# A change to a kernel

A Trainium2 kernel in raw Bass. Each change is traced through the code before it is run; then its result is given, and at the end why.

## The inputs

From the reference program:

~~~python
D_MODEL = 2048
BATCH = 1
SEQ = 512
DEPTH = 2
EPS = 1e-6
GLA_HEADS = 4
GLA_DK = D_MODEL // 16
GLA_DV = D_MODEL // 8
GLA_LOWRANK = 16
GLA_TAU = 16.0
GLA_CHUNK = 64
FOX_HEADS = 8
FOX_DH = D_MODEL // 16
FOX_W = FOX_HEADS * FOX_DH
FOX_BLOCK = 128
S5_WIDTH = D_MODEL
S5_GROUP_CH = 16
S5_GROUPS = S5_WIDTH // S5_GROUP_CH
S5_STATE = 64
N_EVEN = (DEPTH + 1) // 2
N_ODD = DEPTH // 2
AB_SIZES = (GLA_HEADS * GLA_DK, GLA_HEADS * GLA_DK, GLA_HEADS * GLA_DV, GLA_LOWRANK, GLA_HEADS * GLA_DV,
            FOX_W, FOX_W, FOX_W, FOX_HEADS, FOX_W)
AB_IN = sum(AB_SIZES)
MIX_W = GLA_HEADS * GLA_DV + FOX_W
NORM_EPS = 1e-6
BLOCK = 128
LRU_WIDTH = 1024
LRU_BLOCKS = 8
LRU_BLOCK_DIM = LRU_WIDTH // LRU_BLOCKS
CONV_WIDTH = 4
LRU_C = 8.0
SWA_Q_HEADS = 16
SWA_KV_HEADS = 2
SWA_HEAD_DIM = 64
SWA_GROUP = SWA_Q_HEADS // SWA_KV_HEADS
SWA_WIDTH = SWA_Q_HEADS * SWA_HEAD_DIM
SWA_KV_WIDTH = SWA_KV_HEADS * SWA_HEAD_DIM
WINDOW = 128
EVEN_IN = sum(EVEN_SPLITS)
MLA_V = 128
def setup_inputs(seed=0):
    out = dict(first_inputs(seed))
    for name, value in second_inputs(seed + 1).items():
        if name != "x":
            out[name + "_2"] = value
    return out
def setup_inputs(seed=0):
    import zlib
    import numpy as np
    out = dict(_drawn_inputs(seed))
    spreads = {}
    factors = {'ab_norm_g': 5.398,
     'gla_alpha_b': 8.0,
     'gla_head_g': 8.0,
     'fox_f_b': 4.986,
     'c_norm_g': 8.0,
     's5_lambda_re': 64.0,
     's5_lambda_im': 35.216,
     's5_log_step': 36.8,
     's5_b_re': 49.52,
     's5_b_im': 49.832,
     's5_c_re': 49.848,
     's5_c_im': 49.424,
     'glu_b': 8.0,
     'final_norm_g': 4.814,
     'l0_gate_x_b_2': 24.819,
     'l0_gate_a_b_2': 38.659,
     'l0_sinks_2': 8.0,
     'l1_q_norm_2': 8.0,
     'l1_kv_norm_2': 8.0,
     'l1_lambda_q1_2': 8.0,
     'l1_lambda_q2_2': 3.821,
     'l1_subln_2': 29.61}
    for name, (base, spread) in spreads.items():
        noise = np.random.default_rng([zlib.crc32(name.encode()), seed]).standard_normal(out[name].shape)
        drawn = base * np.exp(spread * noise) if base else spread * noise
        out[name] = __import__('jax').numpy.asarray(drawn.astype(out[name].dtype))
    for name, factor in factors.items():
        out[name] = (out[name] * factor).astype(out[name].dtype)
    return out
~~~

## The kernel

This version passes the check below. Parts that the changes do not touch are left out, as marked.

~~~python
from contextlib import ExitStack
import concourse.bass as bass
from concourse import mybir
F32 = mybir.dt.float32
F32R = mybir.dt.float32r
I32 = mybir.dt.int32
ALU = mybir.AluOpType
ACT = mybir.ActivationFunctionType
AX = mybir.AxisListType
P = 128
L = 512
NTOK = L // P
D = 2048
KT = D // P
BLK = 512
MT = BLK // P
PK = 2
RING = 4
AHEAD = 3
EPS = 1e-6
NEG = -1e30
LOWEST = -3e38
GH, GDK, GDV, GRANK, GTAU = 4, 128, 256, 16, 16.0
FH, FD = 8, 128
SG, SC, SP_, ST = 128, 16, 64, 8
SK = L // ST
SPAIR = 8
SSL = SG // (2 * SPAIR)
RB, CW, LRU_C = 8, 4, 8.0
WH, WD, WKV = 16, 64, 2
MH, MNOPE, MROPE, MQR, MKVR = 8, 128, 64, 768, 512
DH, DQK = 8, 64
LAMBDA_INIT = 0.8 - 0.6 * 2.718281828459045 ** -0.3
# ... lines 34 to 40 stand in the diff
ZT_ROWS = 20608
ZN = dict(v=0, fv=1024, u=2048, wv=4096, dv=4224, mv=5248)
ZN_COLS = 6272
class Region:
    def __init__(self, w, kts, c0, blocks, width, form, evac, dst=None, d0=0, arg=None):
        self.w, self.kts, self.c0, self.blocks, self.width = w, kts, c0, blocks, width
# ... lines 47 to 52 stand in the diff
    def cols(self):
        return L if self.form == "T" else self.width
class Attention:
    def __init__(self, *, buf, tiles, heads, comps, dv, scale, key_tiles, products, bias, bias_ready, pool_work, value,
                 kt0, loads, values, units0, jobs0, tiles0, in0, mix, first_wait, sink=None, lam=None, gain=None):
        self.buf, self.tiles, self.heads, self.comps, self.dv, self.scale = buf, tiles, heads, comps, dv, scale
        self.key_tiles, self.products, self.bias, self.bias_ready = key_tiles, products, bias, bias_ready
        self.pool_work, self.value, self.kt0 = pool_work, value, kt0
        self.mix, self.loads, self.values, self.first_wait, self.sink, self.lam, self.gain = mix, loads, values, first_wait, sink, lam, gain
        self.units0, self.jobs0, self.tiles0, self.in0 = units0, jobs0, tiles0, in0
        self.per = heads * NTOK
        self.jobs = tiles * self.per
        self.units = self.jobs * comps
        self.steps = self.jobs + 4
def count_regions(regions):
    piece, bank, stage = 0, [0] * MT, [0] * MT
    for r in regions:
        r.piece0, r.bank0, r.stage0 = piece, list(bank), list(stage)
        piece += r.blocks * r.pieces
        for m in range(r.banks):
            bank[m] += r.blocks
            if r.dst is not None:
                stage[m] += r.blocks
    return piece
VECTORS = dict(
    ab_norm_g=("ab_norm_g", 0, D), c_norm_g=("c_norm_g", 0, D), final_norm_g=("final_norm_g", None, D),
    norm_a=("norm_gains_2", 0, D), norm_b=("norm_gains_2", 1, D), last_g=("final_norm_gain_2", None, D),
    alpha_b=("gla_alpha_b", 0, GH * GDK), head_g=("gla_head_g", 0, GH * GDV), glu_b=("glu_b", 0, D),
    kv_norm=("l1_kv_norm_2", None, MKVR),
    conv_b=("l0_conv_b_2", None, RB * P), lam=("l0_lru_lambda_2", None, RB * P),
    q_norm=("l1_q_norm_2", None, MQR), subln=("l1_subln_2", None, P),
    gx_b=("l0_gate_x_b_2", None, RB * P), ga_b=("l0_gate_a_b_2", None, RB * P),
    conv_w=("l0_conv_w_2", None, CW * RB * P), f_b=("fox_f_b", None, FH))
COL, NROWS = {}, 0
for _name, (_, _, _n) in VECTORS.items():
# ... lines 88 to 91 left out
NCOLS = NROWS + WH
def build(nc, inp, out):
    ctx = ExitStack()
    def sem(name):
        return ctx.enter_context(nc.semaphore(name))
    def dram(name, shape):
        return nc.dram_tensor(name, shape, F32, kind="Internal").ap()
    def sb(name, shape, dtype=F32):
        return ctx.enter_context(nc.sbuf_tensor(name, [P] + shape, dtype))
    def overlay(base, tensors):
        made = {}
        with ExitStack() as scope:
            if base:
                scope.enter_context(nc.sbuf_tensor(f"gap_{base}_{tensors[0][0]}", [P, base // 4], F32))
# ... lines 106 to 112 left out
    negc_dram = dram("negc_dram", (FH, L))
    raw = sb("raw", [RING, PK * BLK])
    whi = sb("whi", [RING, PK * BLK], F32R)
    wlo = sb("wlo", [RING, PK * BLK], F32R)
# ... lines 117 to 119 left out
    cols = sb("cols", [NCOLS])
# ... lines 121 to 125 left out
    rows = sb("rows", [2, P])
# ... lines 127 to 133 left out
    A = overlay(0, [("a_hi", [KT, L], F32R), ("a_lo", [KT, L], F32R)])
    B = overlay(HALF, [("b_hi", [KT, L], F32R), ("b_lo", [KT, L], F32R)])
# ... lines 136 to 138 left out
    AB_HI_LO = {"A": (A["a_hi"], A["a_lo"]), "B": (B["b_hi"], B["b_lo"])}
    X_OF = {"A": (XA["xa"], XA["xa_in"], XA["xa_sq"], XA["xa_n"]),
            "B": (XB["xb"], XB["xb_in"], XB["xb_sq"], XB["xb_n"])}
    pg = [ctx.enter_context(nc.psum_tensor(f"pg{m}", [P, L], F32)) for m in range(MT)]
# ... lines 143 to 145 left out
    raw_in = [sem(f"raw_in{s}") for s in range(RING)]
    hi_ready, lo_ready, w_used = sem("w_hi_ready"), sem("w_lo_ready"), sem("w_used")
# ... lines 148 to 151 left out
    sq_ready, acc_done = sem("squares_ready"), sem("squares_added")
    x_stored = sem("x_stored")
    rs_ready, sd_ready, rstd_ready = sem("square_sum_ready"), sem("deviation_ready"), sem("rstd_ready")
    xn_ready, nh_ready, h_ready = sem("normed_ready"), sem("normed_hi_ready"), sem("normed_lo_ready")
    act_seq, dve_seq = sem("act_seq"), sem("dve_seq")
    glu_in = [sem(f"glu_operands_in{n}") for n in range(2)]
    glu_mid, glu_done, glu_hi, glu_lo = sem("glu_gates"), sem("glu_products"), sem("glu_hi"), sem("glu_lo")
    counts = {}
    def col(name, n=0):
        return cols[:, COL[name] + n:COL[name] + n + 1]
    def serial(eng, s):
        def run(ins):
            counts[s.name] = counts.get(s.name, 0) + 1
            ins.then_inc(s, 1)
            eng.wait_ge(s, counts[s.name])
        return run
    barriers = {}
    def barrier(eng, who):
        barriers[who] = barriers.get(who, 0) + 1
        eng.drain().then_inc(bar, 1)
        eng.wait_ge(bar, 4 * barriers[who])
    def window(w):
        return lambda i, q, c0: w[q * PK * P:(q + 1) * PK * P, bass.ds(c0 + i * BLK, BLK)].rearrange(
            "(k p) n -> p k n", p=P)
    def to_zt(name, row=0):
        return lambda i, m, r: zt[bass.ds(ZT[name] + row + i * BLK + m * P, r.rows(m)), :]
    def to_zn(name):
        return lambda i, m, r: zn[m * P:(m + 1) * P, bass.ds(ZN[name] + i * BLK, r.width)]
    def T(w, c0, n, evac, dst):
        made = []
        if n // BLK:
            made.append(Region(window(w), KT, c0, n // BLK, BLK, "T", evac, to_zt(dst)))
        if n % BLK:
# ... lines 185 to 190 stand in the diff
        return [Region(window(w), KT, 0, D // BLK, BLK, "T", "resid")]
    def as3(name):
        return inp[name][0]
    wab, wc = as3("ab_w_in"), as3("c_w_in")
    w0, w1 = inp["l0_w_in_2"], inp["l1_w_in_2"]
    uq = inp["l1_w_uq_2"].rearrange("(k p) (h c) -> p k h c", p=P, h=MH)
    ukv = inp["l1_w_ukv_2"].rearrange("(k p) (h c) -> p k h c", p=P, h=MH)
# ... lines 198 to 204 stand in the diff
        ("B", resid(as3("ab_w_out"))),
        ("B", N(wc, 0, D, "u") + T(wc, D, D, "silu", "sgate")),
        ("A", [Region(window(as3("glu_w")), KT, 0, D // BLK, BLK, "T", "glu")]),
        ("B", resid(as3("c_w_out"))),
        ("B", T(w0, L0["x"], 1024, "copy", "rx")),
        ("B", T(w0, L0["q"], 1024, "copy", "wq") + T(w0, L0["k"], 128, "copy", "wkv") + N(w0, L0["v"], 128, "wv")),
        ("B", T(w0, L0["gate"], 1024, "silu", "rgate") + T(w0, L0["sgate"], 1024, "silu", "wgate")),
        ("A", resid(inp["l0_w_out_2"])),
        ("A", [Region(window(w1), KT, L1["cq"], 1, BLK, "T", "keep", None, 0, 0),
               Region(window(w1), KT, L1["cq"] + BLK, 1, MQR - BLK, "T", "keep", None, 0, 4),
               Region(window(w1), KT, L1["ckv"], 1, BLK, "T", "keep", None, 0, 6)]
         + T(w1, L1["kr"], MROPE, "copy", "kr")),
        ("A", T(w1, L1["dq"], 1024, "copy", "dq")),
        ("LQ", [Region(heads_of(uq, 4, 0, MNOPE), MQR // P, 0, 2, BLK, "T", "copy", to_zt("qn")),
                Region(heads_of(uq, 8, MNOPE, MROPE), MQR // P, 0, 1, BLK, "T", "copy", to_zt("qr"))]),
        ("LK", [Region(heads_of(ukv, 4, 0, MNOPE), MKVR // P, 0, 2, BLK, "T", "copy", to_zt("kn")),
                Region(heads_of(ukv, 4, MNOPE, P), MKVR // P, 0, 2, BLK, "N", "copy", to_zn("mv"))]),
        ("A", T(w1, L1["dk"], 1024, "copy", "dk") + N(w1, L1["dv"], 1024, "dv")),
        ("A", T(w1, L1["gate"], 1024, "silu", "mgate") + T(w1, L1["dgate"], 1024, "silu", "dgate")),
        ("B", resid(inp["l1_w_out_2"])),
    ]
    (GLA_IN, FOX_IN, AB_GATES, AB_OUT, C_IN, C_GLU, C_OUT, LRU_IN, SWA_IN, L0_GATES, L0_OUT, LATENT_IN, DIFF_Q, MLA_Q, MLA_KV,
     DIFF_KV, L1_GATES, L1_OUT) = range(len(PHASES))
    pieces_in_all = count_regions([r for _, rs in PHASES for r in rs])
    landed, at_slot = [], [0] * RING
    for _, rs in PHASES:
        for r in rs:
            if r.kts != KT:
                r.dmas = PK
            for n in range(r.piece0, r.piece0 + r.blocks * r.pieces):
                at_slot[n % RING] += 16 * r.dmas
                landed.append(at_slot[n % RING])
    def pieces_before(n):
        return PHASES[n][1][0].piece0
    def stores_by(n, m):
        return 16 * sum(r.blocks for _, rs in PHASES[:n + 1] for r in rs if m < r.banks and r.dst is not None)
    def wait_stored(eng, n):
        for m in range(MT):
            eng.wait_ge(stored[m], stores_by(n, m))
    def sp_loads(sp, r):
        for i in range(r.blocks):
            for q in range(r.pieces):
                n = r.piece0 + q + i * r.pieces
                slot = n % RING
                if r.evac == "glu" and i == 0 and q == AHEAD + RING:
                    s5_sp(sp)
# ... lines 251 to 273 stand in the diff
        else:
            eng.wait_ge(bank_ready[m], r.ready0[m] + 1 + i)
    ready = [0] * MT
    for _, rs in PHASES:
        for r in rs:
            r.ready0 = list(ready)
            for m in range(r.banks - 1):
                ready[m] += r.blocks
    def act_piece(act, r, i, q, extra):
        split_hi(act, r.piece0 + i * r.pieces + q + AHEAD)
        if q < r.pieces - 1:
            return
        if r.evac in ("copy", "silu"):
            for m in range(r.banks):
                bank_full(act, r, i, m)
                if r.stage0[m] + i > 0:
                    act.wait_ge(stored[m], 16 * r.stage0[m] + 16 * i)
                nc.scalar.activation(stage[:r.rows(m), m, :r.cols()], pg[m][:r.rows(m), :r.cols()],
                                     ACT.Copy if r.evac == "copy" else ACT.Silu).then_inc(evacd[m], 1)
        elif r.evac == "resid":
            x, _, sq, _ = X_OF["B" if extra["src"] == "A" else "A"]
            for m in range(r.banks):
                act.wait_ge(evacd[m], r.bank0[m] + 1 + i)
                if m >= 2 or i:
                    act.wait_ge(acc_done, extra["acc0"] + m - 1 + i * MT)
                nc.scalar.activation(sq[:, m % 2, :], x[:, i * MT + m, :], ACT.Square).then_inc(sq_ready, 1)
        elif r.evac == "glu":
            for m in range(r.banks):
                bank_full(act, r, i, m)
                if i:
                    act.wait_ge(glu_mid, MT * (i - 1) + m + 1)
                nc.scalar.activation(stage[:, m, :], pg[m][:, :], ACT.Sigmoid,
                                     bias=col("glu_b", MT * i + m)).then_inc(evacd[m], 1)
            for m in range(r.banks):
                n = MT * i + m
                act.wait_ge(glu_done, n + 1)
                nc.scalar.activation(B["b_hi"][:, n, :], G["glu_z"][:, n % 2, :], ACT.Copy).then_inc(glu_hi, 1)
    def dve_piece(dve, r, i, q, extra):
        split_lo(dve, r.piece0 + i * r.pieces + q + AHEAD)
        if q < r.pieces - 1:
            return
        if r.evac == "resid":
            x, xin, _, _ = X_OF["B" if extra["src"] == "A" else "A"]
            for m in range(r.banks):
                bank_full(dve, r, i, m)
                dve.wait_ge(xin_in[m], 16 * (extra["xin0"] + 1) + 16 * i)
                nc.vector.tensor_tensor(x[:, i * MT + m, :], xin[:, m, :], pg[m][:, :], ALU.add).then_inc(evacd[m], 1)
        elif r.evac == "keep":
            for m in range(r.banks):
                bank_full(dve, r, i, m)
                dve.wait_ge(x_stored, 16 * 4)
                nc.vector.tensor_copy(M["latent"][:, r.arg + m, :], pg[m][:, :]).then_inc(evacd[m], 1)
        elif r.evac == "glu":
            for m in range(r.banks):
                n = MT * i + m
                z, g = G["glu_z"][:, n % 2, :], G["glu_g"][:, n % 2, :]
                dve.wait_ge(evacd[m], r.bank0[m] + i + 1)
                dve.wait_ge(glu_in[n % 2], 8 * KT + 32 * (n // 2 + 1))
                nc.vector.tensor_tensor(g, stage[:, m, :], g, ALU.mult).then_inc(glu_mid, 1)
                dve.wait_ge(glu_mid, n + 1)
                nc.vector.tensor_tensor(z, z, g, ALU.mult).then_inc(glu_done, 1)
                dve.wait_ge(glu_hi, n + 1)
                nc.vector.tensor_tensor(B["b_lo"][:, n, :], z, B["b_hi"][:, n, :].bitcast(F32),
                                        ALU.subtract).then_inc(glu_lo, 1)
    def pe_piece(pe, r, i, q, extra):
        hi, lo = extra["hilo"]
        n = r.piece0 + q + i * r.pieces
        slot = n % RING
        pe.wait_ge(lo_ready, n + 1)
        for m in range(r.banks):
            if q == 0 and r.bank0[m] + i > 0:
                pe.wait_ge(evacd[m], r.bank0[m] + i)
            for k in range(PK):
                kt = q * PK + k
                if m == 0 and i == 0 and extra["ready"] is not None and r is extra["first"]:
                    pe.wait_ge(extra["ready"][0], extra["ready"][1] + kt + 1)
                for n_pass, (ws, hs) in enumerate(((whi, hi), (whi, lo), (wlo, hi))):
                    c = k * BLK
                    if r.form == "T":
                        lhsT = ws[:, slot, c + m * P:c + (m + 1) * P]
                        rhs = hs[:, kt, :]
                    else:
                        lhsT = hs[:, kt, m * P:(m + 1) * P]
                        rhs = ws[:, slot, c:c + r.width]
                    ins = nc.tensor.matmul(pg[m][:, :r.cols()], lhsT, rhs, start=(kt == 0 and n_pass == 0),
                                           stop=(kt == r.kts - 1 and n_pass == 2))
            if m == r.banks - 1:
                ins.then_inc(w_used, 1)
            elif q == r.pieces - 1:
                ins.then_inc(bank_ready[m], 1)
    def pool_piece(pool, r, i, q, extra):
        if r.evac == "resid" and q == 0:
            _, xin, _, _ = X_OF["B" if extra["src"] == "A" else "A"]
            if i == 0:
                pool.wait_ge(w_used, r.piece0)
            for m in range(r.banks):
                pool.wait_ge(evacd[m], r.bank0[m] + i)
                pool.dma_start(xin[:, m, :], extra["old"][(i * MT + m) * P:(i * MT + m + 1) * P, :]).then_inc(xin_in[m], 16)
        if r.evac == "glu" and q == 0:
            for m in range(r.banks):
                n = MT * i + m
                if n >= 2:
                    pool.wait_ge(glu_lo, n - 1)
                for name, src in (("glu_z", "z"), ("glu_g", "sgate")):
                    pool.dma_start(G[name][:, n % 2, :], zt[ZT[src] + n * P:ZT[src] + (n + 1) * P, :]).then_inc(glu_in[n % 2], 16)
        if q < r.pieces - 1:
            return
        if r.dst is not None:
            for m in range(r.banks):
                pool.wait_ge(evacd[m], r.bank0[m] + 1 + i)
                pool.dma_start(r.dst(i, m, r), stage[:r.rows(m), m, :r.cols()]).then_inc(stored[m], 16)
        elif r.evac == "resid":
            _, _, sq, _ = X_OF["B" if extra["src"] == "A" else "A"]
            for m in range(r.banks):
                pool.wait_ge(sq_ready, extra["acc0"] + m + 1 + i * MT)
                if m or i or extra["acc0"]:
                    pool.wait_ge(acc_done, extra["acc0"] + m + i * MT)
                if i == 0 and m == 0:
                    nc.gpsimd.tensor_copy(acc[:, :], sq[:, 0, :]).then_inc(acc_done, 1)
                else:
                    nc.gpsimd.tensor_tensor(acc[:, :], acc[:, :], sq[:, m % 2, :], ALU.add).then_inc(acc_done, 1)
    norms = {"n": 0}
    def squares_act(act, x, sq, base):
        for kt in range(KT):
# ... lines 398 to 403 left out
        for kt in range(KT):
# ... lines 405 to 424 left out
    def split_norm_dve(dve, x, xn, gain, hi, lo, j, done):
        def sub(kt):
            dve.wait_ge(nh_ready, done + kt + 1)
            nc.vector.tensor_tensor(lo[:, kt, :], xn[:, kt % 2, :], hi[:, kt, :].bitcast(F32),
                                    ALU.subtract).then_inc(h_ready, 1)
        for kt in range(KT):
# ... lines 431 to 437 left out
    def split_norm_act(act, xn, hi, j, done):
        for kt in range(KT):
            act.wait_ge(xn_ready, xn_after[j] + kt + 1)
            nc.scalar.activation(hi[:, kt, :], xn[:, kt % 2, :], ACT.Copy).then_inc(nh_ready, 1)
    def scale_x_dve(dve, x, gain, j):
        for kt in range(KT):
# ... lines 444 to 453 left out
    def turn_in_pe(pe):
        pe.wait_ge(ident_in, 16)
        pe.wait_ge(made, 1)
        for n in range(4 * NTOK + 2):
# ... lines 458 to 466 left out
            if n == VECTORS_AFTER:
                pe.wait_ge(consts_in, 16 * NCONST)
                for r in range(2):
                    w = min(NROWS - r * P, P)
                    ins = nc.tensor.transpose(pg[3][:, r * P:r * P + w], rows[:w, r, :], ident[:w, :w])
                ins.then_inc(cols_turned, 1)
            if n >= 2:
# ... lines 474 to 477 left out
                nc.tensor.matmul(pg[t][:, :], ones[:, :], XB["xb_sq"][:, n % 2, :], start=(c == 0),
# ... lines 479 to 490 left out
    def turn_in_dve(dve):
        run = serial(dve, dve_seq)
        def add_up(t):
            dve.wait_ge(rs_ready, 4 * (t + 1))
            a = acc[:, t * P:(t + 1) * P]
            run(nc.vector.tensor_copy(a, pg[t][:, :P]))
            for k in range(1, 4):
                ins = nc.vector.tensor_tensor(a, a, pg[t][:, k * P:(k + 1) * P], ALU.add)
                run(ins) if k < 3 else ins.then_inc(acc_done, KT // NTOK)
        for n in range(4 * NTOK):
# ... lines 501 to 504 left out
            if n == VECTORS_AFTER:
                dve.wait_ge(cols_turned, 1)
                nc.vector.tensor_copy(cols[:, :NROWS], pg[3][:, :NROWS]).then_inc(cols_ready, 1)
# ... lines 508 to 524 left out
    def turn_out_act(act, tok):
        for n in range(4 * NTOK):
# ... lines 527 to 530 left out
            nc.scalar.activation(tok[:, t % 2, 4 * c * P:4 * (c + 1) * P], pm[1 + n % 3][:, :], ACT.Copy).then_inc(yt_ev, 1)
# ... lines 532 to 540 left out
    def in_turn(steps):
        for _ in steps:
            pass
    def between(stage_steps, filler, count, pieces, lead=0):
# ... lines 545 to 548 left out
        for n, _ in enumerate(stage_steps):
            while done < pieces and (done - lead) * count < (n + 1) * (pieces - lead):
# ... lines 551 to 561 left out
        for kt in range(KT):
# ... lines 563 to 570 left out
    def mix_dve(dve, n, lo):
        def low(kt):
            dve.wait_ge(mix_hi, KT * n + kt + 1)
            nc.vector.tensor_tensor(lo[:, kt, :], EXM["mx_o"][:, kt % 3, :], mix_hi_of(n)[:, kt, :].bitcast(F32),
                                    ALU.subtract).then_inc(mix_lo, 1)
        for kt in range(KT):
# ... lines 577 to 585 left out
    def mix_hi_of(n):
        return (B["b_hi"], A["a_hi"], B["b_hi"])[n]
    def mix_act(act, n):
        for kt in range(KT):
# ... lines 590 to 593 left out
            nc.scalar.activation(mix_hi_of(n)[:, kt, :], EXM["mx_o"][:, kt % 3, :], ACT.Copy).then_inc(mix_hi, 1)
            yield
    def mix_pe(pe):
        for kt in range(KT):
# ... lines 598 to 616 left out
    ff_z, ff_t, ff_c, ff_one = (V0["g_ff"][:FH, m, :] for m in range(4))
    def forget_read(dve):
# ... lines 619 to 621 left out
        nc.vector.tensor_scalar(ff_z, ff_z, cols[:FH, COL["f_b"]:COL["f_b"] + 1], None, ALU.add).then_inc(ff_read, 1)
    def forget_sums(dve):
# ... lines 624 to 626 left out
        run(nc.vector.tensor_tensor(ff_z, ff_z, ff_t, ALU.subtract))
# ... lines 628 to 630 left out
    def gla_pool(pool):
# ... lines 632 to 634 left out
        pool.dma_start(EX0["g_lr"][:GRANK, :], zt[ZT["lr"]:ZT["lr"] + GRANK, :]).then_inc(shared_in, 16)
        pool.dma_start(EX0["g_up"][:GRANK, :], inp["gla_alpha_up"][0]).then_inc(shared_in, 16)
        pool.dma_start(EX0["g_masks"][:, :, :], inp["masks"].rearrange("p (l j) -> p l j", l=LEVELS)).then_inc(shared_in, 16)
        def load_head(h):
# ... lines 639 to 641 left out
            pool.dma_start(V0["g_q"][:, s, :], zt[ZT["q"] + h * P:ZT["q"] + (h + 1) * P, :]).then_inc(gla_in[s], 16)
            pool.dma_start(V0["g_k"][:, s, :], zt[ZT["k"] + h * P:ZT["k"] + (h + 1) * P, :]).then_inc(gla_in[s], 16)
# ... lines 644 to 648 left out
        for h in range(GH):
            s = h % 2
            for lv in range(1, LEVELS + 1):
# ... lines 652 to 661 left out
                if lv == 3 and h == 0:
                    pool.dma_start(ff_z, zt[ZT["ff"]:ZT["ff"] + FH, :]).then_inc(ff_in, 16)
# ... lines 664 to 674 left out
    def gla_pe(pe):
        def gate_logits(h):
# ... lines 677 to 680 left out
            nc.tensor.matmul(pm[0][:, :], EX0["g_up"][:GRANK, h * P:(h + 1) * P], EX0["g_lr"][:GRANK, :],
# ... lines 682 to 754 left out
    def gla_act(act):
        run = serial(act, act_seq)
        def gate_ln(h):
# ... lines 758 to 766 left out
            if forget:
                nc.scalar.activation(ff_t, ff_t, ACT.Ln, bias=onecol[:FH, 0:1]).then_inc(ff_ln, 1)
# ... lines 769 to 774 left out
        def copy_kt(h):
            act.wait_ge(gkt_ready, h + 1)
            nc.scalar.activation(V0["g_kt"][:, :, :], pm[1][:, :], ACT.Copy).then_inc(gktok_ready, 1)
# ... lines 778 to 813 left out
    def gla_dve(dve):
# ... lines 815 to 828 left out
        def log_decays(h):
# ... lines 830 to 837 left out
            tt(V0["g_kd"][:, :].rearrange("p (c t) -> p c t", t=P), b3, b3[:, :, P - 1:P].broadcast_to([P, NTOK, P]),
               ALU.subtract).then_inc(gdl_ready, 1)
# ... lines 840 to 846 left out
        def diff(h, lv):
# ... lines 848 to 853 left out
            tt(V0["g_e"][:, n % 2, :].rearrange("p (c t) -> p c t", t=2 * step), v,
               v[:, :, step - 1:step].broadcast_to([P, L // (2 * step), 2 * step]), ALU.subtract).then_inc(gd_ready, 1)
# ... lines 856 to 921 left out
    att = dict(
# ... lines 923 to 926 left out
    def head_rows(name):
        return lambda t: zt[ZT[name] + t * P:ZT[name] + (t + 1) * P, :]
    def place(a, j):
        return j // a.per, j // NTOK % a.heads, j % NTOK
    def att_pe(pe, a):
# ... lines 932 to 942 left out
        def turn(j):
            _, count = a.key_tiles(place(a, j)[2])
# ... lines 945 to 955 left out
        def pv(j):
# ... lines 957 to 962 left out
            rows = slice(h * a.dv, (h + 1) * a.dv)
            for b in range(count):
                ins = nc.tensor.matmul(pm[3][rows, qb * P:(qb + 1) * P], a.value(t, h, first + b),
# ... lines 966 to 982 left out
    def att_act(act, a):
        run = serial(act, act_seq)
        def exp(u):
            n = a.units0 + u
            t, h, _ = place(a, u // a.comps)
# ... lines 988 to 996 left out
        def copy(j):
            n = a.jobs0 + j
            _, count = a.key_tiles(place(a, j)[2])
# ... lines 1000 to 1002 left out
            nc.scalar.activation(a.buf["pt"][:, n % 2, :count * P], pm[2][:, :count * P],
                                 ACT.Copy).then_inc(att["copied"], 1)
        def take(t):
            act.wait_ge(att["pv"], a.jobs0 + (t + 1) * a.per)
            if a.gain is not None:
# ... lines 1008 to 1012 left out
                nc.scalar.activation(a.buf["raw"][:, t % 2, :], pm[3][:, :], ACT.Copy).then_inc(att["freed"], 1)
            else:
                if a.kt0 + t >= 2:
                    act.wait_ge(mix_out[t % 2], tile_stored(a.mix, a.kt0 + t - 2))
                nc.scalar.activation(a.buf["o"][:, t % 2, :], pm[3][:, :], ACT.Copy).then_inc(att["freed"], 1)
# ... lines 1018 to 1022 left out
        for j in range(a.steps):
# ... lines 1024 to 1028 left out
            if 2 <= j <= a.jobs + 1:
                copy(j - 2)
# ... lines 1031 to 1033 left out
    def att_dve(dve, a):
# ... lines 1035 to 1037 left out
        def maxes(u):
# ... lines 1039 to 1041 left out
            _, count = a.key_tiles(qb)
# ... lines 1043 to 1052 left out
        def norm(u):
            n = a.units0 + u
            _, count = a.key_tiles(place(a, u // a.comps)[2])
# ... lines 1056 to 1069 left out
        def gained(t):
# ... lines 1071 to 1076 left out
            vec.scalar_tensor_tensor(out=o, in0=a.buf["raw"][:, t % 2, :], scalar=a.gain, in1=rstd[:, :],
# ... lines 1078 to 1088 left out
    def att_pool(pool, a):
        def load_operands(t):
            if a.tiles0 + t >= 2:
                pool.wait_ge(att["nmax"], a.units0 + max(t - 1, 0) * a.per * a.comps)
            for dst, src in a.loads[0](t):
                pool.dma_start(dst, src).then_inc(att_in[t % 2], 16)
        def load_values(t):
            if a.tiles0 + t >= 2:
                pool.wait_ge(att["pv"], a.jobs0 + max(t - 1, 0) * a.per)
            for dst, src in a.values(t):
                pool.dma_start(dst, src).then_inc(att_in[t % 2], 16)
# ... lines 1100 to 1126 left out
    def fox_loads(t):
        s = t % 2
        rows = lambda name: zt[ZT[name] + t * P:ZT[name] + (t + 1) * P, :]
        return [(V1["f_nc"][:, s, :], negc_dram[t:t + 1, :].broadcast_to([P, L])),
                (V1["f_q"][:, s, :], rows("fq")), (V1["f_k"][:, s, :], rows("fk"))]
# ... lines 1132 to 1139 left out
    def fox_bias_pool(pool, t):
        pool.wait_ge(att_in[t % 2], 64 * (t // 2) + 48)
        for qb in range(NTOK):
            at = qb * (qb + 1) // 2 * P
            ins = nc.gpsimd.tensor_tensor(V1["f_bias"][:, t % 2, at:at + (qb + 1) * P], V1["f_nc"][:, t % 2, :(qb + 1) * P],
                                          wide[:, (NTOK - 1 - qb) * P:], ALU.add)
            ins.then_inc(fb_ready, 1)
    FOX = Attention(
        buf=dict(p=V1["f_p"], pt=V1["f_pt"], o=V1["f_o"], small=V1["f_small"]), tiles=FH, heads=1, comps=1, dv=FD,
# ... lines 1149 to 1163 left out
    def lru_pool(pool):
# ... lines 1165 to 1169 left out
        def load(n):
# ... lines 1171 to 1174 left out
            pool.dma_start(V2["r_x"][:, s, CW - 1:], zt[ZT["rx"] + n * P:ZT["rx"] + (n + 1) * P, :]).then_inc(ru_in[s], 16)
# ... lines 1176 to 1196 left out
    def lru_act(act):
        sp = V2["r_sp"]
        run = serial(act, act_seq)
        act.wait_ge(ru_e, 3)
        run(nc.scalar.activation(sp[:, 0, :], cols[:, COL["lam"]:COL["lam"] + RB], ACT.Abs))
# ... lines 1202 to 1227 left out
    def lru_dve(dve):
        run = serial(dve, dve_seq)
        vec, sp = nc.vector, V2["r_sp"]
# ... lines 1231 to 1248 left out
        vec.tensor_scalar(sp[:, 1, :], cols[:, COL["lam"]:COL["lam"] + RB], -1.0, 0.0, ALU.mult, ALU.max).then_inc(ru_e, 1)
        for pair in range(RB // 2 + 1):
# ... lines 1251 to 1268 left out
            at = lambda name, n: V2[name][:, n % 4, :]
            dve.wait_ge(ru_a, 4 * pair)
            for n in last:
                run(vec.tensor_tensor(V2["r_m"][:, n % 2, :], at("r_a", n), at("r_a", n), ALU.mult))
                vec.scalar_tensor_tensor(out=at("r_r", n), in0=V2["r_m"][:, n % 2, :], scalar=1.0, in1=at("r_r", n), op0=ALU.add,
                                         op1=ALU.mult).then_inc(ru_m, 1)
            for n in last:
                run(vec.tensor_tensor(at("r_i", n), at("r_i", n), at("r_y", n), ALU.mult))
            for n in last:
                dve.wait_ge(ru_q, n + 1)
                run(vec.tensor_tensor(at("r_i", n), at("r_i", n), at("r_r", n), ALU.mult))
                if n >= 2:
                    dve.wait_ge(mix_out[n % 2], tile_stored(1, n - 2))
                vec.tensor_tensor_scan(V2["r_o"][:, n % 2, :], at("r_a", n), at("r_i", n), 0.0, ALU.mult, ALU.add).then_inc(ru_o, 1)
# ... lines 1283 to 1286 left out
    def swa_first(pool):
# ... lines 1288 to 1291 left out
        pool.dma_start(V3["w_k"][:WD, :, :], zt[ZT["wkv"]:ZT["wkv"] + WKV * WD, :].rearrange("(n d) t -> d n t", d=WD)).then_inc(shared_in, 16)
        pool.dma_start(V3["w_v"][:, :, :], zn[:, ZN["wv"]:ZN["wv"] + WKV * WD].rearrange("(b p) c -> p b c", p=P)).then_inc(shared_in, 16)
    def swa_loads(t):
        s = t % 2
        return [(V3["w_q"][:WD, s, :, :], zt[ZT["wq"] + t * P:ZT["wq"] + (t + 1) * P, :].rearrange("(h d) t -> d h t", d=WD))]
# ... lines 1297 to 1300 left out
    SWA = Attention(
        buf=dict(p=V3["w_p"], pt=V3["w_pt"], o=V3["w_o"], small=V3["w_small"]), tiles=WH // 2, heads=2, comps=1, dv=WD,
# ... lines 1303 to 1313 left out
    lt_sq, lt_ss, lt_sd, lt_n, lt_hi, lt_lo = (sem(f"latent_{n}") for n in ("squares", "sum", "deviation", "normed", "hi", "lo"))
    LATENTS = [(0, 6, MQR, "q_norm"), (6, 4, MKVR, "kv_norm")]
    LATENT_STEPS = 11
    LATENT_EVACS = [PHASES[LATENT_IN][1][2].bank0[m] + 1 for m in range(MT)]
    def latent_part(part, g):
        return M["lq_" + part][:, g, :] if g < 6 else M["lk_" + part][:, g - 6, :]
    def latent_pe(pe):
        for j, (first, n, _, _) in enumerate(LATENTS):
# ... lines 1322 to 1327 left out
    def latent_act(act):
        for j, (first, n, width, _) in enumerate(LATENTS):
            for g in range(first, first + n):
# ... lines 1331 to 1338 left out
                if g == first + n - 1:
                    act.wait_ge(lt_ss, first + n)
                    nc.scalar.activation(EXL["l_rs"][:, j, :], pm[j][:, :], ACT.Sqrt, scale=1.0 / width,
                                         bias=eps[:, 0:1]).then_inc(lt_sd, 1)
                yield
        for g in range(10):
            act.wait_ge(lt_n, g + 1)
            nc.scalar.activation(latent_part("hi", g), EXL["l_n"][:, g % 2, :], ACT.Copy).then_inc(lt_hi, 1)
        yield
    def latent_dve(dve):
# ... lines 1349 to 1351 left out
        for j, (first, n, _, gain) in enumerate(LATENTS):
            dve.wait_ge(lt_sd, j + 1)
            run(nc.vector.reciprocal(EXL["l_rs"][:, j, :], EXL["l_rs"][:, j, :]))
            for g in range(first, first + n):
# ... lines 1356 to 1361 left out
                nc.vector.tensor_tensor(latent_part("lo", g), EXL["l_n"][:, g % 2, :], latent_part("hi", g).bitcast(F32),
                                        ALU.subtract).then_inc(lt_lo, 1)
# ... lines 1364 to 1373 left out
    def rope_loads(act):
        wait_stored(act, MLA_Q)
        act.wait_ge(w_used, pieces_before(DIFF_KV))
        qr = zt[ZT["qr"]:ZT["qr"] + MH * MROPE, :].rearrange("(j r) t -> r j t", r=P)
        kr = zt[ZT["kr"]:ZT["kr"] + MROPE, :]
# ... lines 1379 to 1389 left out
    def rope_dve(dve):
# ... lines 1391 to 1405 left out
        run(vec.tensor_tensor(l[:, 5:6], l[:, 3:4], l[:, 2:3], ALU.subtract))
# ... lines 1407 to 1411 left out
    def rows_of(name, t):
        return zt[ZT[name] + t * P:ZT[name] + (t + 1) * P, :]
# ... lines 1414 to 1426 left out
    buf4 = dict(p=V4["m_p"], pt=V4["m_pt"], o=V4["m_o"], small=V4["m_small"], sq=V4["m_sq"], raw=V4["m_raw"])
# ... lines 1428 to 1447 left out
    NG = 2 * SPAIR
# ... lines 1449 to 1498 left out
    def s5_pre_dve(dve):
# ... lines 1500 to 1535 left out
        for out_, a, b, op in ((S_CR, (S_NR, S_LR), (None, S_LI), ALU.add), (S_CI, (None, S_LR), (S_NR, S_LI), ALU.subtract)):
# ... lines 1537 to 1557 left out
    def spread(eng, blocks, done):
        by_g = V6["s_MG"][:, :, :].rearrange("p (j g) x -> p g j x", g=2)
        for b in blocks:
            i, g = b // 2, b % 2
            eng.dma_start(by_g[i * SC:(i + 1) * SC, g, :, i * SC:], V6["s_K"][g * SC:(g + 1) * SC, :, :P - i * SC]).then_inc(done, 16)
    def s5_sp(sp):
        sp.wait_ge(bar, 4 * BARRIERS_BEFORE_S5)
        for sl in range(SSL + 1):
            if sl < SSL:
# ... lines 1567 to 1571 left out
                for n, name in enumerate(("s5_b_re", "s5_b_im")):
                    src = inp[name][0, g0:g0 + NG].rearrange("(j g) p c -> g p j c", g=2)
                    for g in range(2):
                        sp.dma_start(V5["s_b"][g * SP_:(g + 1) * SP_, n, :, :], src[g]).then_inc(s5_in, 16)
                sp.dma_start(V5["s_u"][:SK, :, :], zn[:, ZN["u"] + sl * CH:ZN["u"] + (sl + 1) * CH].rearrange(
                    "(k t) c -> k t c", t=ST)).then_inc(s5_in, 16)
                for n, name in enumerate(("s5_c_re", "s5_c_im")):
                    for r in range(2):
                        src = inp[name][0, g0 + 8 * r:g0 + 8 * r + 8].rearrange("g c p -> (g c) p")
                        for twice in range(2):
                            sp.dma_start(V5["s_cn"][:, 2 * n + r, twice * SP_:(twice + 1) * SP_], src).then_inc(s5_in, 16)
# ... lines 1583 to 1588 left out
    def s5_pool(pool):
        def store_z(sl):
            pool.wait_ge(s5_ze, 2 * sl + 2)
            rows_of = zt[ZT["z"] + sl * CH:ZT["z"] + (sl + 1) * CH, :].rearrange("(j g c) t -> g j c t", g=2, c=SC)
# ... lines 1593 to 1608 left out
    def s5_pe(pe):
        def turn_c(sl):
# ... lines 1611 to 1613 left out
            for n in range(2):
                for r in range(2):
                    ins = nc.tensor.transpose(pg[2][:, (2 * n + r) * P:(2 * n + r + 1) * P], V5["s_cn"][:, 2 * n + r, :], ident[:, :])
            ins.then_inc(s5_ct, 1)
        def turn_u(sl):
# ... lines 1619 to 1621 left out
            for g in range(NG):
                ins = nc.tensor.transpose(pg[g // 8][:, g % 8 * SK:(g % 8 + 1) * SK], V8["s_ug"][:SK, g, :],
                                          ident[:SK, :SK])
            ins.then_inc(s5_ut, 1)
        def turn_y(sl):
            pe.wait_ge(s5_ye, sl + 1)
            for i in range(ST):
                ins = nc.tensor.transpose(pg[2 + i // 4][:, i % 4 * P:(i % 4 + 1) * P], V8["s_y"][:, i, :], ident[:, :])
# ... lines 1630 to 1633 left out
        for sl in range(SSL):
# ... lines 1635 to 1645 left out
            for n in range(2):
                for g in range(NG):
                    rows = slice(g % 2 * SP_, (g % 2 + 1) * SP_)
                    ins = nc.tensor.matmul(pg[n][rows, g // 2 * SK:(g // 2 + 1) * SK], V6["s_BT"][:, n, g // 2, rows],
# ... lines 1650 to 1675 left out
    def s5_act(act):
        run = serial(act, act_seq)
        def u_by_group(sl):
# ... lines 1679 to 1681 left out
            nc.scalar.activation(V8["s_ug"][:SK, :, :].rearrange("k g (t c) -> k g t c", c=SC),
                                 V5["s_u"][:SK, :, :].rearrange("k t (g c) -> k g t c", c=SC), ACT.Copy).then_inc(s5_ug, 1)
        def gelu(sl):
            if sl:
                act.wait_ge(s5_zs, 32 * sl)
            for h in range(2):
                act.wait_ge(s5_yt, 2 * sl + h + 1)
                nc.scalar.activation(V7["s_z"][:, :, :].rearrange("p g (k t) -> p t g k", t=ST)[:, 4 * h:4 * h + 4],
                                     pg[2 + h][:, :].rearrange("p (t g k) -> p t g k", t=4, g=2),
                                     ACT.Gelu_apprx_tanh).then_inc(s5_ze, 1)
        u_by_group(0)
        for sl in range(SSL):
            act.wait_ge(s5_bt, sl + 1)
            for n in range(4):
                ins = nc.scalar.activation(V6["s_BT"][:, n // 2, n % 2 * 4:n % 2 * 4 + 4, :], pm[n][:, :], ACT.Copy)
                run(ins)
            for g in range(2):
                rows = slice(g * SP_, (g + 1) * SP_)
                ins = nc.scalar.activation(V5["s_BP"][rows, :, :, g, :], V5["s_B"][rows, :, :, :], ACT.Copy)
                run(ins) if g == 0 else ins.then_inc(s5_bte, 1)
            act.wait_ge(s5_ut, sl + 1)
            for h in range(2):
                ins = nc.scalar.activation(V6["s_UT"][:, 8 * h:8 * h + 8, :], pg[h][:, :], ACT.Copy)
# ... lines 1705 to 1713 left out
            for h in range(2):
                ins = nc.scalar.activation(V6["s_K"][:2 * SC, 4 * h:4 * h + 4, :], pm[h][:2 * SC, :], ACT.Copy)
# ... lines 1716 to 1723 left out
            for h in range(2):
                ins = nc.scalar.activation(
                    V8["s_y"][:, :, :].rearrange("p t (j c) -> p j t c", c=SC)[:, 4 * h:4 * h + 4],
                    pm[2 + h][:, :].rearrange("p (j t c) -> p j t c", j=4, t=ST), ACT.Copy)
                run(ins) if h == 0 else ins.then_inc(s5_ye, 1)
        gelu(SSL - 1)
    def s5_dve(dve):
# ... lines 1731 to 1733 left out
        for sl in range(SSL):
# ... lines 1735 to 1738 left out
            for n in range(2):
                for g in range(2):
                    rows = slice(g * SP_, (g + 1) * SP_)
                    ins = vec.tensor_copy(V5["s_c"][rows, n, :, :],
                                        pg[2][rows, 2 * n * P:2 * (n + 1) * P].rearrange("p (j g c) -> p j g c", g=2, c=SC)[:, :, g, :])
# ... lines 1744 to 1747 left out
            for n in range(2):
                run(tt(t[:, 0, :, 0, :], V5["s_b"][:, n, :, :], over_c(S_CR), ALU.mult))
                run(tt(t[:, 1, :, 0, :], V5["s_b"][:, 1 - n, :, :], over_c(S_CI), ALU.mult))
                run(tt(V5["s_B"][:, n, :, :], t[:, 0, :, 0, :], t[:, 1, :, 0, :], ALU.subtract if n == 0 else ALU.add))
            power = lambda table, c, n: V6[table][:, c, :n, js].rearrange("p e j -> p j e").unsqueeze(3).broadcast_to([P, SPAIR, n, SC])
            for n in range(2):
# ... lines 1754 to 1756 left out
                ins = tt(V5["s_L"][:, n, :, :, :], t[:, 0, :, :ST, :], t[:, 1, :, :ST, :], ALU.subtract if n == 0 else ALU.add)
# ... lines 1758 to 1767 left out
            for n in range(2):
# ... lines 1769 to 1771 left out
                if n == 0:
                    run(tt(V5["s_C"][:, 0, :, :, :], t[:, 0, :, :, :], t[:, 1, :, :, :], ALU.subtract))
                else:
                    vec.scalar_tensor_tensor(out=V5["s_C"][:, 1, :, :, :], in0=t[:, 0, :, :, :], scalar=-1.0,
                                             in1=t[:, 1, :, :, :], op0=ALU.mult, op1=ALU.subtract).then_inc(s5_c, 1)
# ... lines 1777 to 1779 left out
            v = lambda n: pg[n][:, :].rearrange("p (j k) -> p j k", j=SPAIR)
            for n in range(2):
                run(tt(w[:, n, :, :], v(n), cs[:, 0, :, :], ALU.mult))
                run(tt(w2[:, n, :, :], v(1 - n), cs[:, 1, :, :], ALU.mult))
                run(tt(w[:, n, :, :], w[:, n, :, :], w2[:, n, :, :], ALU.add if n == 0 else ALU.subtract))
# ... lines 1785 to 1790 left out
            for n in range(2):
                run(tt(w[:, 0, :, :m], w2[:, n, :, :m], cs[:, 0, :, :m], ALU.mult))
                run(tt(w[:, 1, :, :m], w2[:, 1 - n, :, :m], cs[:, 1, :, :m], ALU.mult))
                for g in range(2):
                    rows = slice(g * SP_, (g + 1) * SP_)
                    ins = tt(x[rows, n, :, g, 1:], w[rows, 0, :, :m], w[rows, 1, :, :m], ALU.subtract if n == 0 else ALU.add)
                    run(ins) if n + g < 2 else ins.then_inc(s5_xp, 1)
            dve.wait_ge(s5_xp, sl + 1)
    def z_pool(pool):
        for kt in range(KT):
            if kt >= 2:
                pool.wait_ge(h_ready, H0_Z + kt - 1)
            pool.dma_start(G["glu_z"][:, kt % 2, :], zt[ZT["z"] + kt * P:ZT["z"] + (kt + 1) * P, :]).then_inc(glu_in[kt % 2], 16)
    def z_act(act):
        for kt in range(KT):
            act.wait_ge(glu_in[kt % 2], 16 * (kt // 2 + 1))
            nc.scalar.activation(A["a_hi"][:, kt, :], G["glu_z"][:, kt % 2, :], ACT.Copy).then_inc(nh_ready, 1)
    def z_dve(dve):
        for kt in range(KT):
            dve.wait_ge(nh_ready, H0_Z + kt + 1)
            nc.vector.tensor_tensor(A["a_lo"][:, kt, :], G["glu_z"][:, kt % 2, :], A["a_hi"][:, kt, :].bitcast(F32),
                                    ALU.subtract).then_inc(h_ready, 1)
    H0 = {0: 0, 1: 16, "z": 32, 3: 48, 4: 64}
    H0_Z = H0["z"]
    DETAILS = {
        GLA_IN: dict(ready=(h_ready, H0[0])), AB_OUT: dict(old=xds[0], acc0=16, xin0=0, ready=(mix_lo, 0)),
        C_IN: dict(ready=(h_ready, H0[1])), C_GLU: dict(ready=(h_ready, H0["z"])), C_OUT: dict(old=xds[1], acc0=32, xin0=4),
        LRU_IN: dict(ready=(h_ready, H0[3])), L0_OUT: dict(old=xds[2], acc0=64, xin0=8, ready=(mix_lo, KT)),
        LATENT_IN: dict(ready=(h_ready, H0[4])), MLA_Q: dict(ready=(lt_lo, 0)), MLA_KV: dict(ready=(lt_lo, 6)),
        L1_OUT: dict(old=xds[3], acc0=80, xin0=12, ready=(mix_lo, 2 * KT))}
    def details(n):
        d = dict(ready=None, old=None, acc0=0, xin0=0)
        d.update(DETAILS.get(n, {}))
        side, regions = PHASES[n]
        d["src"], d["first"] = side, regions[0]
        d["hilo"] = {"A": AB_HI_LO["A"], "B": AB_HI_LO["B"], "LQ": (M["lq_hi"], M["lq_lo"]),
                     "LK": (M["lk_hi"], M["lk_lo"])}[side]
        return d
    def products(eng, n, piece):
        d = details(n)
        for r in PHASES[n][1]:
            for i in range(r.blocks):
                for q in range(r.pieces):
                    piece(eng, r, i, q, d)
                    yield
    def pieces_of(n):
        return sum(r.blocks * r.pieces for r in PHASES[n][1])
# ... lines 1838 to 1853 left out
    def mixed(steps, eng, piece, n):
        rest = products(eng, n, piece)
        for kt, _ in enumerate(steps):
            if kt % PK:
# ... lines 1858 to 1861 left out
    def _(sp):
        sp.dma_start(ident[:, :], inp["ident"]).then_inc(ident_in, 16)
        sp.wait_ge(made, 5)
        for name, (src, index, n) in VECTORS.items():
            v = inp[src] if index is None else inp[src][index]
            if len(v.shape) == 2:
                v = v.rearrange("a b -> (a b)")
            row, width = COL[name], min(n, P)
            sp.dma_start(rows[row % P:row % P + n // width, row // P, :width],
                         v.rearrange("(k p) -> k p", p=width)).then_inc(consts_in, 16)
        sp.dma_start(cols[:, COL["sinks"]:COL["sinks"] + WH],
# ... lines 1873 to 1875 left out
        for _, regions in PHASES:
# ... lines 1877 to 1879 left out
    def _(pool):
# ... lines 1881 to 1885 left out
        mixed(mix_pool(pool, 0, ZT["gate"], AB_GATES), pool, pool_piece, AB_OUT)
# ... lines 1887 to 1904 left out
        mixed(mix_pool(pool, 1, ZT["rgate"], L0_GATES), pool, pool_piece, L0_OUT)
# ... lines 1906 to 1912 left out
        mixed(mix_pool(pool, 2, ZT["mgate"], L1_GATES), pool, pool_piece, L1_OUT)
        turn_out_pool(pool, XB["xb_tok"])
    @block.tensor
    def _(pe):
# ... lines 1917 to 1947 left out
    def _(act):
# ... lines 1949 to 1952 left out
        split_norm_act(act, XB["xb_n"], A["a_hi"], 0, 0)
# ... lines 1954 to 1977 left out
        split_norm_act(act, XB["xb_n"], A["a_hi"], 4, 64)
# ... lines 1979 to 1989 left out
    def _(dve):
# ... lines 1991 to 1994 left out
        nc.vector.memset(rows[:, :, :], 0.0).then_inc(made, 1)
        turn_in_dve(dve)
        rstd_dve(dve, 0)
        split_norm_dve(dve, XB["xb"], XB["xb_n"], "ab_norm_g", A["a_hi"], A["a_lo"], 0, 0)
# ... lines 1999 to 2020 left out
        mixed(mix_dve(dve, 1, A["a_lo"]), dve, dve_piece, L0_OUT)
        rstd_dve(dve, 4)
        split_norm_dve(dve, XB["xb"], XB["xb_n"], "norm_b", A["a_hi"], A["a_lo"], 4, 64)
# ... lines 2024 to 2040 left out
def shape_constants():
# ... lines 2042 to 2044 left out
    before = np.where(k > q, 0.0, NEG).astype(np.float32)
# ... lines 2046 to 2056 left out
    steps = np.broadcast_to(np.arange(SK, dtype=np.float32), (P, SK)).copy()
    return {"ident": np.eye(P, dtype=np.float32), "wide": wide, "band": np.concatenate([before, causal], 1),
            "masks": masks.reshape(P, -1), "rope": rope.reshape(P, -1), "steps": steps}
def kernel(**inputs):
# ... lines 2061 to 2067 left out
    for name, a in given.items():
        arrays["in_" + name] = a
        inp[name] = nc.dram_tensor("in_" + name, a.shape, mybir.dt.from_np(a.dtype), kind="ExternalInput").ap()
# ... lines 2071 to 2074 left out
~~~

## The check

Each version is built for the chip and then run in the instruction-level simulator with its race detector on. The run must end, and the outputs must be finite and agree with the reference within bounds. A version can fail by a data race, a semaphore race, a deadlock, NaN or inf, wrong values, a read of memory that it has not written, or a refusal by the build. The simulator fills memory that was never written with NaN and refuses most reads of bytes that still belong to an earlier tile.

## Change 1, to the kernel above

~~~diff
--- before.py
+++ after.py
@@ -34,7 +34,7 @@
 AB = dict(q=0, k=512, v=1024, lr=2048, gate=2064, fq=3088, fk=4112, fv=5136, ff=6160, fgate=6168)
 L0 = dict(x=0, gate=1024, q=2048, k=3072, v=3200, sgate=3328)
 L1 = dict(cq=0, ckv=768, kr=1280, gate=1344, dq=2368, dk=3392, dv=4416, dgate=5440)
-ZT = dict(lr=0, ff=128, q=256, k=768, gate=1280, fgate=2304, fq=3328, fk=4352,
+ZT = dict(lr=0, ff=16, q=256, k=768, gate=1280, fgate=2304, fq=3328, fk=4352,
           sgate=5376, z=7424,
           rx=9472, rgate=10496, wgate=11520, wq=12544, wkv=13568,
           kr=13824, mgate=13952, dgate=14976, dq=16000, dk=17024, qn=18048, qr=19072, kn=19584)
@@ -47,6 +47,7 @@
         self.form, self.evac, self.dst, self.d0, self.arg = form, evac, dst, d0, arg
         self.pieces = kts // PK
         self.dmas = 1
+        self.joined = None
         self.banks = -(-width // P) if form == "T" else MT
     def rows(self, m):
         return min(P, self.width - m * P) if self.form == "T" else P
@@ -185,6 +186,14 @@
             lo = n // BLK * BLK
             made.append(Region(window(w), KT, c0 + lo, 1, n % BLK, "T", evac, to_zt(dst, lo)))
         return made
+    def beside_in_one(w, parts, evac, dst):
+        r = Region(window(w), KT, parts[0][0], 1, sum(n for _, n in parts), "T", evac, to_zt(dst))
+        r.joined, at = [], 0
+        for c0, n in parts:
+            r.joined.append((at, n, c0))
+            at += n
+        r.dmas = len(parts)
+        return [r]
     def N(w, c0, n, dst):
         return [Region(window(w), KT, c0, max(n // BLK, 1), min(n, BLK), "N", "copy", to_zn(dst))]
     def resid(w):
@@ -198,7 +207,7 @@
     def heads_of(w, n, c0, width):
         return lambda i, q, _: w[:, q * PK:(q + 1) * PK, i * n:(i + 1) * n, c0:c0 + width]
     PHASES = [
-        ("A", T(wab, AB["lr"], GRANK, "copy", "lr") + T(wab, AB["ff"], FH, "copy", "ff")
+        ("A", beside_in_one(wab, [(AB["lr"], GRANK), (AB["ff"], FH)], "copy", "lr")
          + T(wab, AB["q"], 1024, "copy", "q") + N(wab, AB["v"], 1024, "v")),
         ("A", T(wab, AB["fq"], 2048, "copy", "fq") + N(wab, AB["fv"], 1024, "fv")),
         ("A", T(wab, AB["gate"], 1024, "silu", "gate") + T(wab, AB["fgate"], 1024, "silu", "fgate")),
@@ -251,23 +260,30 @@
                 if n >= RING:
                     sp.wait_ge(lo_ready, n - RING + 1)
                 src = r.w(i, q, r.c0)
-                if r.dmas == PK:
+                if r.joined:
+                    for at, width, c0 in r.joined:
+                        sp.dma_start(raw[:, slot, :].rearrange("p (k n) -> p k n", k=PK)[:, :, at:at + width],
+                                     r.w(i, q, c0)[:, :, :width]).then_inc(raw_in[slot], 16)
+                elif r.dmas == PK:
                     for k in range(PK):
                         sp.dma_start(raw[:, slot, k * BLK:(k + 1) * BLK].rearrange("p (h c) -> p h c", h=src.shape[2]),
                                      src[:, k]).then_inc(raw_in[slot], 16)
                 else:
                     sp.dma_start(raw[:, slot, :].rearrange("p (k n) -> p k n", k=PK), src).then_inc(raw_in[slot], 16)
+    used_columns = [r.width for _, rs in PHASES for r in rs for _ in range(r.blocks * r.pieces)]
+    def used(ring, n):
+        w = used_columns[n]
+        return ring[:, n % RING, :] if w == BLK else ring[:, n % RING, :].rearrange("p (k c) -> p k c", k=PK)[:, :, :w]
     def split_hi(act, n):
         if n < pieces_in_all:
             act.wait_ge(raw_in[n % RING], landed[n])
             if n >= RING:
                 act.wait_ge(w_used, n - RING + 1)
-            nc.scalar.activation(whi[:, n % RING, :], raw[:, n % RING, :], ACT.Copy).then_inc(hi_ready, 1)
+            nc.scalar.activation(used(whi, n), used(raw, n), ACT.Copy).then_inc(hi_ready, 1)
     def split_lo(dve, n):
         if n < pieces_in_all:
             dve.wait_ge(hi_ready, n + 1)
-            nc.vector.tensor_tensor(wlo[:, n % RING, :], raw[:, n % RING, :], whi[:, n % RING, :].bitcast(F32),
-                                    ALU.subtract).then_inc(lo_ready, 1)
+            nc.vector.tensor_tensor(used(wlo, n), used(raw, n), used(whi, n).bitcast(F32), ALU.subtract).then_inc(lo_ready, 1)
     def bank_full(eng, r, i, m):
         if m == r.banks - 1:
             eng.wait_ge(w_used, r.piece0 + r.pieces + i * r.pieces)
~~~

### Trace

1. The hunks in order.
 - `ZT`: `ff` moves from DRAM row 128 to row 16 of `zt`.
 - `Region`: a new field `joined`, default None.
 - `beside_in_one`: one T region of summed width, with `joined` as (offset, width, source column), and `dmas` 2.
 - `PHASES[GLA_IN]`: the `lr` and `ff` regions become one region of width 16 + 8 = 24.
 - `sp_loads`: a branch that loads only the named columns into `raw`, with 16 on `raw_in[slot]` per DMA.
 - `used_columns` and `used`: a view of a ring slot that covers only `r.width` columns of each k half.
 - `split_hi` and `split_lo`: these read and write only that view of `raw`, `whi` and `wlo`. Semaphores stay `hi_ready`, `lo_ready`, `w_used`.

2. Row layout in `zt`. `to_zt("lr")` gives rows `0 + 0 + 0`, count `r.rows(0)` = min(128, 24) = 24, so rows 0..23. Readers take `zt[ZT["lr"]:ZT["lr"] + GRANK]` = 0..15 and `zt[ZT["ff"]:ZT["ff"] + FH]` = 16..23. The next tensor, `q`, starts at row 256. The offsets in `joined` are (0, 16, 2048) and (16, 8, 6160), so output row 16 is the first forget column. Layout agrees.

3. Source bounds. `window` takes 512 columns from c0, then `[:, :, :width]` cuts them. For `ff`, 6160 + 512 = 6672. The input width is 512+512+1024+16+1024+3072+8+1024 = 7192, so the window stays inside. Destination `raw[:, slot, :]` viewed as (k 2)(n 512), columns 0:16 and 16:24: shapes [128, 2, 16] and [128, 2, 8] match the sources. Both sides have partitions in dim 0, as a DMA needs.

4. Could the load count be off? The `landed` loop adds `16 * r.dmas` per piece. The joined region has kts = KT, so `if r.kts != KT` leaves its `dmas` at 2: 32 per piece. Pieces 0..3 land at 32 in slots 0..3, pieces 4..7 at 64, and piece 8, which is the first of `q`, at 80. `sp_loads` tests `r.joined` before `r.dmas == PK`, so it issues two DMAs of 16 each: 32. Two transfers share the semaphore, but the wait asks for their full sum, and the next load into the slot waits `lo_ready` n - RING + 1. No partial count can satisfy the wait.

5. Piece and bank counts. Each region with KT = 16 has 8 pieces per block, and `lr` and `ff` had one block each, so the total falls by 8 and the slot phase modulo 4 is kept. The joined region has `banks` = -(-24 // 128) = 1. `bank_full` for m = 0 waits `w_used` at 8. `evacd[0]` and `stored[0]` counts come from `count_regions` and `stores_by`, so they lose one store everywhere together. `bank_ready` gains nothing from a one-bank region, in both versions. The `ready` wait still belongs to `regions[0]`, the joined region.

6. What does the split write for piece 0? `used_columns[0]` = 24, so `used(whi, 0)` is `whi[:, 0, :]` as (k 2)(c 512) cut to `[:, :, :24]`: columns 0..23 and 512..535. `split_lo` writes the same columns of `wlo`. Both operands have shape [128, 2, 24], elements are 4 bytes and the base is aligned, so the forms are ordinary SBUF operands for ScalarE and VectorE. `raw` at these columns was filled by the two DMAs.

7. What does TensorE read for piece 0? The region has form T, and `pe_piece` is unchanged:
 `lhsT = ws[:, slot, c + m * P:c + (m + 1) * P]`.
 With m = 0 and k = 0 this is columns 0..127; with k = 1, columns 512..639. The width of the region does not enter. The output is `pg[m][:, :r.cols()]`, all 128 partitions. So every one of the three passes loads 128 weight columns, of which only 24 were written.

8. Were columns 24..127 written earlier by something else? `whi` and `wlo` come from `sb(...)` as tensors of their own, outside the overlays, and their printed writers are `split_hi` and `split_lo`. The joined region is the first in `PHASES`, so pieces 0..3 are the first ever use of slots 0..3. Before the change the loader brought 512 columns and the split covered the full `PK * BLK`, so the surplus columns held finite weights. Could a start-up memset cover them? The `memset` lines feeding `made` are mostly left out; the one printed fills `rows`. A fill of the rings would have had no purpose in the old code, whose splits wrote every byte. The bytes are therefore unwritten when the first matmul reads `whi[:, 0, 24:128]`.

9. Would the bad values stay harmless? In `lhsT.T @ rhs` each weight column feeds one output partition, so NaN columns 24..127 make `pg[0]` partitions 24..127 NaN. The evacuation reads `pg[m][:r.rows(m), ...]`, 24 partitions, and the next region begins with `start`, which overwrites. So final outputs might stay finite, but the matmul itself already reads memory never written, and NaN sits in PSUM.

10. Other narrow regions. `kr` has width 64: TensorE reads 128 columns, with 64..127 left over from earlier full pieces, hence written and finite; its evacuation takes 64 rows. Width 128 for `k`, and 256 for the two latent regions (two banks), match 128 times the banks. N form with width 128 reads `c:c + r.width` exactly. The overwrite of a slot waits `w_used`, so the stale reads are ordered too.

11. Weighing. Addresses, DMA counts and semaphores agree. One fault is certain on every schedule: the first product of `GLA_IN` loads ring columns 24..127 that the narrowed split no longer fills. It is expected to be met as a read of unwritten memory at the first matmul of piece 0. A report as NaN on the way is the second possibility, and a pass would need the simulator to tolerate unused NaN rows.

Verdict before the run: it reads memory that it has not written, or goes out of bounds (chance of passing: 7 in 100).

### Result

The version read memory that it had not written, or went out of bounds.

~~~text
RuntimeError: Attempt to read data for sbuf tensor whi (id: 7) accessed memory that's partially uninitialized
~~~

## Trying a fix

Steps 7 and 8 found this fault. The `whi` of the message is the ring that the first pass of piece 0 reads over columns 0..127, while only 24 columns per k half are written. The repair narrows weight operand and output to `r.rows(m)`, which also covers `kr`.

~~~diff
--- before.py
+++ after.py
@@ -367,10 +367,10 @@
                     c = k * BLK
                     if r.form == "T":
-                        lhsT = ws[:, slot, c + m * P:c + (m + 1) * P]
+                        lhsT = ws[:, slot, c + m * P:c + m * P + r.rows(m)]
                         rhs = hs[:, kt, :]
                     else:
                         lhsT = hs[:, kt, m * P:(m + 1) * P]
                         rhs = ws[:, slot, c:c + r.width]
-                    ins = nc.tensor.matmul(pg[m][:, :r.cols()], lhsT, rhs, start=(kt == 0 and n_pass == 0),
+                    ins = nc.tensor.matmul(pg[m][:r.rows(m), :r.cols()], lhsT, rhs, start=(kt == 0 and n_pass == 0),
                                            stop=(kt == r.kts - 1 and n_pass == 2))
             if m == r.banks - 1:
~~~

Piece 0 now reads exactly columns 0..23 and 512..535 of both rings and writes 24 PSUM partitions, the same ones that the evacuation reads. Full banks and the N form keep 128 rows, and no count or allocation changes. The next region starts its own accumulation over all partitions. What remains is a build rule on a 24-column float32r operand, or a left-out reader that relied on the old rows; both look unlikely. Chance of passing: 88 in 100.

The patched version passed the check.

The run confirms that the narrowed weight slice and output together pass the check; neither edit ran alone, and the patched version was not run on a chip. For the check, the patch cures the fault: the unwritten columns are no longer read. It adds no wait and gives up no part of the change. The wider `kr` read was safe before, so the pass does not show that narrowing it was needed.

## Why change 1 failed

The deciding rule, that the weights a matmul reads may not include unwritten bytes, comes from the checker's message. Before the change, these reads were protected because the loader and the split filled all 1024 elements of each slot.

By the code a chip's results would not suffer: each weight column feeds one output partition, the evacuation takes `[:r.rows(m)]`, and the next group on the bank begins with `start`. The Trainium skill's PSUM page says that a `first_mm` matmul overwrites its outputs.

On a chip. Only the checker objects to this; by the code and the pages no harm to the result on a chip follows (not run).

The trace in hindsight. The verdict before the run was right. Steps 6 to 8 decided it. Step 10 is false where it says "256 for the two latent regions (two banks)": only the region with `MQR - BLK` = 768 - 512 = 256 has that width; the `ckv` region has width `BLK`, 512, with four banks. The conclusion there stands, since 512 is also 128 times its banks. Step 8 rested partly on left-out `memset` lines; the message settles that no start-up fill covers all of what is read of `whi`. It does not test the harmlessness argued in step 9, nor the stale `kr` columns in step 10. Those were no second fault, and the patched version no longer reads them.

To carry over. When a change narrows the columns that a load or split writes into a ring slot, compare that width with the slice each matmul takes as its weights, starting with the slot's first use.
